# A change to a kernel

A Trainium2 kernel in raw Bass for eight cores. Each change is traced through the code before it is run; then its result is given, and at the end why.

## The inputs

From the reference program:

~~~python
D_MODEL = 2048
BATCH = 1
SEQ = 512
DEPTH = 1
D_RNN = 2048
RNN_BLOCKS = 16
RNN_BLOCK = D_RNN // RNN_BLOCKS
RNN_CONV = 4
LRU_C = 8.0
D_CONV = 2048
CONF_WIDTH = 31
MEM_LEN = 256
XA_HEADS = 4
XA_HEAD_DIM = D_MODEL // XA_HEADS
N_KEYS = 128
N_EXPERTS = N_KEYS * N_KEYS
PEER_HEADS = 8
PEER_KEY_DIM = 128
PEER_HALF = PEER_KEY_DIM // 2
PEER_TOPK = 16
PEER_HK = PEER_HEADS * PEER_TOPK
PEER_TOKEN_BLOCK = 128
DN_ALPHA = (2 * DEPTH) ** 0.25
DN_BETA = (8 * DEPTH) ** -0.25
LN_EPS = 1e-5
IN_WIDTH = 2 * D_RNN + 2 * D_CONV + 2 * D_MODEL
IN_SPLITS = (D_RNN, 2 * D_RNN, 2 * D_RNN + D_CONV, 2 * D_RNN + 2 * D_CONV, 2 * D_RNN + 2 * D_CONV + D_MODEL)
kernel_name = 'hybrid_rglru_conformer_peer_deepnorm'
~~~

The reference program's inputs, by name, type and shape, before any split over the cores:

~~~text
x: float32 [1, 512, 2048]
mem: float32 [1, 256, 2048]
w_in: float32 [1, 2048, 12288]
b_in: float32 [1, 12288]
rnn_conv_w: float32 [1, 4, 2048]
rnn_conv_b: float32 [1, 2048]
rnn_w_a: float32 [1, 16, 128, 128]
rnn_b_a: float32 [1, 2048]
rnn_w_x: float32 [1, 16, 128, 128]
rnn_b_x: float32 [1, 2048]
rnn_lambda: float32 [1, 2048]
w_rnn_out: float32 [1, 2048, 2048]
conf_dw_w: float32 [1, 31, 2048]
conf_dw_b: float32 [1, 2048]
conf_ln_g: float32 [1, 2048]
conf_ln_b: float32 [1, 2048]
w_conf_out: float32 [1, 2048, 2048]
b_conf_out: float32 [1, 2048]
w_mix_out: float32 [1, 2048, 2048]
ln1_g: float32 [1, 2048]
ln1_b: float32 [1, 2048]
xa_w_q: float32 [1, 2048, 2048]
xa_w_k: float32 [1, 2048, 2048]
xa_w_v: float32 [1, 2048, 2048]
xa_w_o: float32 [1, 2048, 2048]
ln2_g: float32 [1, 2048]
ln2_b: float32 [1, 2048]
peer_w_q: float32 [1, 2048, 1024]
peer_sub_keys: float32 [1, 2, 128, 64]
peer_u: float32 [1, 16384, 2048]
peer_v: float32 [1, 16384, 2048]
ln3_g: float32 [1, 2048]
ln3_b: float32 [1, 2048]
~~~

## The kernel

This version passes the check below. Parts that the changes do not touch are left out, as marked.

~~~python
from contextlib import ExitStack
import concourse.bass as bass
from concourse import mybir
F32 = mybir.dt.float32
F32R = mybir.dt.float32r
U32 = mybir.dt.uint32
ACT = mybir.ActivationFunctionType
ALU = mybir.AluOpType
AX_X = mybir.AxisListType.X
CORES = 8
P = 128
D = 2048
HALF = D // 2
SEQ = 512
OWN = SEQ // CORES
KC = D // P
HK = KC // 2
# ... lines 18 to 20 left out
WIN = 96
HALO = WIN - OWN
# ... lines 23 to 31 left out
_n = 0
for _name, _w in (("b_xr", KC), ("rnn_w", RNN_K * KC), ("rnn_b", KC), ("b_a", KC), ("b_x", KC), ("lam", KC),
                  ("b_gr", KC), ("conf_w", CONF_K * KC), ("conf_b", KC), ("conf_g", KC), ("conf_be", KC)):
    COLS[_name] = _n
    _n += _w
NCOLS = _n
IDENT, PAIRS, ONES, DIAG, STACK = range(5)
# ... lines 39 to 52 stand in the diff
def at(c):
    start = (c % HK) * P + (c // HK) * OWN
    return slice(start, start + OWN)
class Count:
    def __init__(self, sem, known):
        self.sem, self.known, self.values = sem, known, {}
    def mark(self, name):
        assert name not in self.values, name
        self.values[name] = len(self.values) + 1
        return 1
    def at(self, name):
        return self.known[name] if self.known else 1
def mixer_order():
    names = ("cg0", "ca0"), ("cg1", "ca1"), ("gr", "grnn", "gconf", "rnn", "cfo")
    window0, window1, squares = ([(n, k) for n in part for k in range(KC if part is names[2] else HK)] for part in names)
    gr, grnn, gconf, rnn, cfo = (squares[i * KC:(i + 1) * KC] for i in range(5))
    early, late = rnn[:KC - 4], rnn[KC - 4:]
    slots = [window0[:4], window0[4:10], window0[10:], gr[:3] + window1[:4], window1[4:10], window1[10:],
             gr[3:10], gr[10:], grnn[:8], grnn[8:], gconf[:8], gconf[8:],
             early[:7], early[7:] + cfo[:2], cfo[2:9], cfo[9:]]
    return slots, late
SLOTS, REST = mixer_order()
HEAD_ORDER = (0, 2, 1, 3)
# ... lines 76 to 84 stand in the diff
            if i == 1 and c + 1 < KC:
                order.append(("xr", c + 1))
    return order + REST, LATER
def program(nc, dram, known):
    top = ExitStack()
    counts = {}
    with top:
        def sb(name, shape, dt=F32, ctx=top):
            return ctx.enter_context(nc.sbuf_tensor(name, shape, dt))
        def sem(name):
            return top.enter_context(nc.semaphore(name))
# ... lines 96 to 98 left out
        psum = top.enter_context(nc.psum_tensor("psum", [P, 8, BANK], F32))
# ... lines 100 to 109 left out
        ring = [sb(f"ring{i}", [P, D]) for i in range(RING)]
        tm = [sb(f"work{i}", [P, HALF]) for i in range(3)]
        xres = sb("residual", [P, HALF])
        cwin = sb("conf_window", [P, KC * WIN])
        hown = sb("h_own", [P, HALF])
        actx = ExitStack()
        xc = sb("lru_conv", [P, SEQ], ctx=actx)
        r1 = {i: sb(f"conv{i}", [P, HALF], ctx=actx) for i in range(2)}
# ... lines 118 to 144 stand in the diff
        spread = sb("act_spread", [P, OWN * OWN], ctx=dctx)
        x_rows = sb("x_rows", [P, D], F32R, dctx)
        x2_hi = sb("x2_hi", [P, HALF], F32R, dctx)
        x2_lo = sb("x2_lo", [P, HALF], F32R, dctx)
        pick = sb("pick_row", [P, OWN * QUAD], F32R, dctx)
        s16, i16, best, places, keys_of, wide_e, gate_e, wide_g = (
            [sb(f"pick_{n}{g}", [P, w], ctx=dctx) for g in range(PARTS)] for n, w in (
                ("s16", 2 * TOPK), ("i16", 2 * TOPK), ("best", TOPK), ("place", 2 * TOPK), ("keys", 2 * TOPK),
                ("experts", QUAD), ("exp", TOPK), ("gates", QUAD)))
# ... lines 154 to 156 left out
        gates = sb("expert_gates", [P, OWN], ctx=dctx)
        total = sb("gate_total", [P, 3 * PARTS], ctx=dctx)
        iota_f = sb("iota_f", [P, TOPK], ctx=dctx)
        iota_u = sb("iota_u", [P, TOPK], U32, dctx)
        dots = sb("dots", [P, 2 * OWN], ctx=dctx)
        poly = sb("gelu_poly", [P, OWN], ctx=dctx)
        dctx.close()
        t1, t2, gfm = tm
        sp = [cst[:, k * KC:(k + 1) * KC] for k in range(8)]
        *cst_sum, conf_mean, conf_sd = (cstat[:, k * OWN:(k + 1) * OWN] for k in range(4))
        cwq, keys = cwin[:, 0:HALF], cwin[:, HALF:HALF + 2 * NK]
# ... lines 168 to 172 left out
        xr_bank = psum[:, 0, :]
# ... lines 174 to 177 left out
            v = vec[:, COLS[name] + k * KC:COLS[name] + (k + 1) * KC]
            return v.unsqueeze(2).to_broadcast([P, KC, OWN])
        def by_slot(v):
            return v.rearrange("p (s t) -> p s t", t=OWN)
        V, A, E, G = count("vector_done"), count("scalar_done"), count("tensor_done"), count("pool_done")
        tile_used = count("tile_used")
        loaded = [sem(f"ring_loaded{i}") for i in range(SLOTS_ALL)]
# ... lines 185 to 194 stand in the diff
        order_a, order_b = load_order()
        place, last, nth = {}, {}, {}
# ... lines 197 to 204 stand in the diff
            nth[t] = nth[last[i]] + 1 if i in last else 1
            last[i] = t
        def tile(t):
            return ring[place[t]]
        def in_ring(eng, t):
# ... lines 210 to 216 stand in the diff
                k = int(name[-1])
                for n, start, w in ((OWN, 0, BANK), (HALO, BANK, M)):
                    for b in range(P // n):
                        part = src[k * HALF + b * w:k * HALF + (b + 1) * w]
                        eng.dma_start(dst[b * n:(b + 1) * n, start:start + w], part.unsqueeze(0).to_broadcast([n, w]))\
                           .then_inc(row_in[name], 16)
                return
            src = dram["rows"][ROWS.index(name)]
            for k in range(2):
                eng.dma_start(dst[k * OWN:(k + 1) * OWN, :],
                              src[k * HALF:(k + 1) * HALF].unsqueeze(0).to_broadcast([OWN, HALF]))\
                   .then_inc(row_in[name], 16)
        with nc.Block() as block:
            @block.sync
# ... lines 231 to 258 stand in the diff
                        sp.dma_start(row_pick[:, :], dram["ln_row_pick"]).then_inc(ln_in, 16)
                for t in order_b:
                    load(t)
                    if t == ("pq", 0):
                        sp.dma_start(keys, dram["keys"]).then_inc(keys_in, 16)
                sp.wait_ge(A.sem, A.at("x2_hi"))
                sp.wait_ge(V.sem, V.at("x2_lo"))
                for part, src in enumerate((x2_hi, x2_lo)):
                    for k in range(2):
                        sp.dma_start(x_rows[part * OWN:(part + 1) * OWN, k * HALF:(k + 1) * HALF].bitcast(F32),
                                     src[k * OWN:(k + 1) * OWN, :].bitcast(F32)).then_inc(rows_moved, 16)
                for b in range(2):
                    sp.wait_ge(V.sem, V.at(f"ln3_x{b}"))
                    sp.dma_start(dram["out"][:, b * BANK:(b + 1) * BANK], xres[:, b * BANK:(b + 1) * BANK])\
                      .then_inc(out_sent, 16)
                sp.wait_ge(out_sent, 32)
            @block.gpsimd
# ... lines 276 to 286 stand in the diff
                for g in range(PARTS):
                    pool.memset(wide_e[g][:, :], 0.0).then_inc(G.sem, G.mark(f"wide_e{g}"))
                    pool.memset(wide_g[g][:, :], 0.0).then_inc(G.sem, G.mark(f"wide_g{g}"))
                pool.iota(iota_u[:, :], [[1, TOPK]], base=0, channel_multiplier=0).then_inc(G.sem, G.mark("iota"))
                for g in range(2 * OWN):
                    if g < OWN and g % QUADS == 0:
                        pool.wait_ge(V.sem, V.at(f"rows{g // QUADS}"))
                    if g < SLOTS_ALL:
                        pool.wait_ge(tile_used.sem, tile_used.at(last[g]))
                    else:
                        old = g - SLOTS_ALL
                        if old < OWN:
                            pool.wait_ge(V.sem, V.at(f"dot{old}_1"))
                        else:
                            pool.wait_ge(E.sem, E.at(f"down{old - OWN}"))
                    t = g % OWN
                    pool.indirect_dma_start(ring[g % SLOTS_ALL][:, :], None, dram["peer_u" if g < OWN else "peer_v"],
                                            bass.IndirectOffsetOnAxis(ap=rows[:, t:t + 1], axis=0))\
                        .then_inc(gathered[g % SLOTS_ALL], 16)
            @block.tensor
            def _(pe):
                def square_tile(p, lhs, t, first, last, w=HALF):
                    in_ring(pe, t)
                    for b in range(w // BANK):
                        for k in range(2):
                            lhs_k = lhs[b][k] if isinstance(lhs, list) else lhs
                            ins = pe.matmul(psum[k * OWN:(k + 1) * OWN, 2 * p + b, :], lhs_k,
                                            tile(t)[:, k * w + b * BANK:k * w + (b + 1) * BANK], start=first, stop=last)
                    ins.then_inc(tile_used.sem, tile_used.mark(t))
                def window_tile(t):
                    in_ring(pe, t)
                    for r in range(2):
# ... lines 319 to 331 stand in the diff
                def transposes(name, src, p, halves_of=None):
                    for j in range(HK):
                        if halves_of and j % 4 == 0:
                            pe.wait_ge(V.sem, V.at(f"{halves_of}{j // 4}"))
# ... lines 336 to 365 stand in the diff
                    for to, start, matrix in ((win_own["cg"], 0, IDENT), (win_halo["cg"], BANK, DIAG)):
                        for j in range(to.shape[-1] // P):
                            ins = pe.matmul(to[:, j * P:(j + 1) * P], t2[:, start + j * P:start + (j + 1) * P],
                                            square[matrix], start=True, stop=True)
                    ins.then_inc(E.sem, E.mark(f"T_c{k}"))
                def conf_stat(i):
                    pe.wait_ge(V.sem, V.at(f"conf_sum{i}"))
                    pe.matmul(psum[:, 4 + i, 0:OWN], square[ONES], cst_sum[i], start=True, stop=True)\
                      .then_inc(E.sem, E.mark(f"conf_stat{i}"))
                def lru_out(k):
                    pe.wait_ge(V.sem, V.at("gconf"))
# ... lines 377 to 386 stand in the diff
                        if c == 3 and i == 2:
                            pe.wait_ge(const_in, 16)
                            window_transposes(0)
                        if c == 6 and i == 3:
                            window_transposes(1)
                        if c == 8 and i == 3:
# ... lines 393 to 404 left out
                        elif n == "cfo":
                            pe.wait_ge(V.sem, V.at("conf_out"))
                            square_tile(2, r1[0][:, at(k)], t, k == 0, k == KC - 1)
                        elif n == "rnn":
                            lru_out(k)
                        elif n == "grnn":
# ... lines 411 to 416 left out
                for t in REST:
# ... lines 418 to 429 left out
                def norm(n, bank, p=None):
                    for i, ready in enumerate((V, A)):
                        if p is not None:
# ... lines 433 to 436 left out
                for k in range(KC):
                    square_tile(3, t2[:, at(k)], ("mix", k), k == 0, k == KC - 1)
                    if k in (5, 7, 9, 11):
# ... lines 440 to 444 left out
                        for j in range(4):
                            for m in range(2):
                                c = i * 4 + j
                                ins = pe.transpose(psum[:, 2 * (i % 2) + j // 2, (j % 2) * M + m * P:(j % 2) * M + (m + 1) * P],
                                                   mem[:, m * D + c * P:m * D + (c + 1) * P], square[IDENT])
# ... lines 450 to 489 left out
                def p_mem(g):
                    pe.wait_ge(A.sem, A.at(f"p_t{g}"))
                    for i, taken in enumerate((A, V)):
                        if g:
                            pe.wait_ge(taken.sem, taken.at(f"pm{g - 1}_{i}"))
                        for j in range(HK):
                            c = i * HK + j
                            for m in range(2):
                                ins = pe.matmul(pair(1 + i)[:, j * P:(j + 1) * P], mem[:, m * D + c * P:m * D + (c + 1) * P],
                                                p_t[:, g * M + m * P:g * M + (m + 1) * P], start=m == 0, stop=m == 1)
                        ins.then_inc(E.sem, E.mark(f"pm{g}_{i}"))
                def value_tiles(g):
                    pe.wait_ge(A.sem, A.at(f"pm{g}_0"))
                    pe.wait_ge(V.sem, V.at(f"pm{g}_1"))
                    for r in range(HK):
                        t = ("v", g * HK + r)
                        in_ring(pe, t)
                        for q in range(2):
                            c = 2 * r + q
                            for k in range(2):
                                ins = pe.matmul(psum[k * OWN:(k + 1) * OWN, g, :],
                                                pm_t[:, g * D + c * P + k * OWN:g * D + c * P + (k + 1) * OWN],
                                                tile(t)[:, q * HALF + k * BANK:q * HALF + (k + 1) * BANK],
# ... lines 513 to 544 left out
                def query_tiles(j):
                    for r in range(2):
                        t = ("pq", 2 * j + r)
                        in_ring(pe, t)
                        for q in range(HK):
                            c = HK * r + q
# ... lines 551 to 588 left out
                for n in range(OWN):
# ... lines 590 to 592 left out
                    if n == EARLY_DOTS + 1:
                        by_expert(PARTS - 1, wide_e, "experts", 0)
                        for g in range(PARTS):
                            by_expert(g, wide_g, "gates", 1)
                    t = PARTS * (n % QUADS)
                    for k in range(2):
# ... lines 599 to 601 left out
                        for b in range(2):
                            ins = pe.matmul(psum[:, 2 + 2 * (i % 3) + b, :],
                                            pick[:, t * QUAD:(t + PARTS) * QUAD],
                                            x_rows[:, k * HALF + b * BANK:k * HALF + (b + 1) * BANK],
# ... lines 606 to 611 left out
                for n in range(OWN):
# ... lines 613 to 615 left out
                    pe.wait_ge(gathered[g % SLOTS_ALL], 16 * (g // SLOTS_ALL + 1))
                    for b in range(2):
                        for k in range(2):
                            ins = pe.matmul(psum[k * OWN:(k + 1) * OWN, b, :], spread[:, n * OWN:(n + 1) * OWN],
                                            ring[g % SLOTS_ALL][:, k * HALF + b * BANK:k * HALF + (b + 1) * BANK],
                                            start=n == 0, stop=n == OWN - 1)
                    ins.then_inc(E.sem, E.mark(f"down{n}"))
# ... lines 623 to 634 stand in the diff
                       .then_inc(A.sem, A.mark(f"th_c{k}"))
                def window_in(k):
                    act.wait_ge(E.sem, E.at(f"T_c{k}"))
                    for i, (n, src, w) in enumerate(((OWN, win_own["cg"], BANK), (HALO, win_halo["cg"], M))):
                        to = HALO if n == OWN else 0
                        win = cwin[:, :].rearrange("p (b j h t) -> p b j h t", b=P // n, h=2, t=WIN)
# ... lines 641 to 654 stand in the diff
                    if c:
# ... lines 656 to 664 stand in the diff
                        act.wait_ge(V.sem, V.at(f"own{c - 1}"))
                    act.activation(la[:, :], psum[:, 2, :], ACT.Tanh, bias=half_b[:, c:c + 1], scale=0.5)\
                       .then_inc(A.sem, A.mark(f"thr{c}"))
                    act.activation(ix[:, :], psum[:, 3, :], ACT.Tanh, bias=half_b[:, KC + c:KC + c + 1], scale=0.5)\
                       .then_inc(A.sem, A.mark(f"thi{c}"))
                    act.wait_ge(V.sem, V.at(f"la{c}"))
                    act.activation(tv[:, :], la[:, :], ACT.Tanh, scale=decay[:, c:c + 1])\
                       .then_inc(A.sem, A.mark(f"tanh{c}"))
                    act.activation(sq[:, :], la[:, :], ACT.Exp, scale=decay[:, KC + c:KC + c + 1])\
                       .then_inc(A.sem, A.mark(f"a2{c}"))
                    act.activation(av[:, :], la[:, :], ACT.Exp, scale=decay[:, c:c + 1])\
                       .then_inc(A.sem, A.mark(f"a{c}"))
                    act.wait_ge(V.sem, V.at(f"m2{c}"))
                    act.activation(sq[:, :], sq[:, :], ACT.Sqrt, scale=-1.0).then_inc(A.sem, A.mark(f"root{c}"))
# ... lines 679 to 690 stand in the diff
                act.activation(sp[3], sp[2], ACT.Ln).then_inc(A.sem, A.mark("sp_ln"))
                act.wait_ge(vec_in, 16)
                for c in range(KC):
                    if c == 0:
                        load_row(act, "b_cg0", xres)
                        load_row(act, "b_ca0", gfm)
                    if c in (3, 6):
# ... lines 698 to 704 left out
                    if c == 11:
                        act.wait_ge(V.sem, V.at(f"conv_add1_{CONF_K - 1}"))
                        load_row(act, "b_out", cwq)
                    lru_first(c)
                    if c in (3, 6):
                        window_in(c // 6)
                    if c == 3:
# ... lines 712 to 720 stand in the diff
                    if c == 10:
                        act.wait_ge(V.sem, V.at("grnn"))
                        load_row(act, "b_gconf", xres)
                        act.activation(t1[:, :], t1[:, :], ACT.Tanh, scale=0.5).then_inc(A.sem, A.mark("th_rnn"))
                    if c == 12:
                        act.wait_ge(V.sem, V.at("gconf"))
                        act.dma_start(xres[:, :], dram["x_own"]).then_inc(res_in, 16)
# ... lines 728 to 736 left out
                    if c + 1 < KC and (c + 1) % GATE_PAIR == 0:
# ... lines 738 to 750 left out
                for i in (0, 2):
                    act.wait_ge(E.sem, E.at(f"T_mem{i}"))
                    act.activation(mem_t[:, i * 4 * M:(i + 1) * 4 * M], pair(0), ACT.Copy)\
# ... lines 754 to 776 left out
                def probs_in(g):
                    act.wait_ge(E.sem, E.at(f"T_p{g}"))
                    act.activation(p_t[:, g * M:(g + 1) * M], psum[:, 6 + g, 0:M], ACT.Copy)\
                       .then_inc(A.sem, A.mark(f"p_t{g}"))
                def p_mem_in(g):
                    act.wait_ge(E.sem, E.at(f"pm{g}_0"))
                    act.activation(pm_t[:, g * D:g * D + HALF], pair(1), ACT.Copy).then_inc(A.sem, A.mark(f"pm{g}_0"))
# ... lines 784 to 796 left out
                act.wait_ge(tile_used.sem, tile_used.at(("v", HK - 1)))
# ... lines 798 to 804 left out
                act.activation(x2_hi[:, :], xres[:, :], ACT.Copy).then_inc(A.sem, A.mark("x2_hi"))
                act.activation(pick[:, :].rearrange("p (t m) -> p t m", m=QUAD),
                               square[STACK][:, 0:OWN].unsqueeze(2).to_broadcast([P, OWN, QUAD]), ACT.Copy)\
                   .then_inc(A.sem, A.mark("pick"))
                act.wait_ge(tile_used.sem, tile_used.at(("pq", HK - 1)))
                act.activation(t1[:, P:BANK], psum[:, 3, P:], ACT.Copy).then_inc(A.sem, A.mark("pq_tm_others"))
                act.wait_ge(E.sem, E.at("T_pq_others"))
                act.activation(pq_fm[:, P:BANK], psum[:, 5, P:], ACT.Copy).then_inc(A.sem, A.mark("pq_fm_others"))
# ... lines 813 to 818 left out
                    g = slice(i * QUADS, (i + 1) * QUADS)
                    act.activation(poly[:, g], poly[:, g], ACT.Tanh, scale=GELU_C).then_inc(A.sem, A.mark(f"gelu{i}"))
                act.wait_ge(A.sem, A.at("root_table2"))
                act.activation(stat[:, 7:8], eps[:, :], ACT.Sqrt).then_inc(A.sem, A.mark("root_table3"))
                norm("ln3", 2, xres[:, :], t1[:, :])
            @block.vector
            def _(dve):
# ... lines 826 to 835 stand in the diff
                    if k:
                        dve.wait_ge(E.sem, E.at("T_c0"))
                    dve.wait_ge(tile_used.sem, tile_used.at((f"ca{k}", HK - 1)))
                    for n, to, row in (("cg", t1, xres), ("ca", t2, gfm)):
                        dve.tensor_tensor(to[:, 0:BANK], win_own[n], row[:, 0:BANK], ALU.add)\
                           .then_inc(V.sem, V.mark(f"{n}{k}_own"))
                        dve.tensor_tensor(to[:, BANK:BANK + M], win_halo[n], row[:, BANK:BANK + M], ALU.add)\
                           .then_inc(V.sem, V.mark(f"{n}{k}"))
                    dve.wait_ge(V.sem, V.at(f"ca{k}"))
                    dve.wait_ge(A.sem, A.at(f"th_c{k}"))
# ... lines 846 to 852 stand in the diff
                        dve.wait_ge(G.sem, G.at("pad"))
                    dve.scalar_tensor_tensor(xp[:, RNN_K - 1:], xr_bank, col("b_xr", c), mask[:, :],
                                             ALU.add, ALU.mult).then_inc(V.sem, V.mark(f"xp{c}"))
                def lru_conv(c):
                    for k in range(1, RNN_K):
                        if k == 1:
                            dve.wait_ge(V.sem, V.at(f"xp{c}"))
                            dve.wait_ge(A.sem, A.at(f"conv{c}_0"))
                        else:
# ... lines 862 to 874 stand in the diff
                def weights_of(name, h, k=0):
                    v = vec[:, COLS[name] + k * KC:COLS[name] + (k + 1) * KC]
                    return v.rearrange("p (j h) -> p j h", h=2)[:, :, h].unsqueeze(2).to_broadcast([P, HK, OWN])
                def tap(h, k):
                    if k == 0:
                        dve.wait_ge(A.sem, A.at(f"cwin{h}_1"))
                    src = win[:, :, k + 2:k + 2 + OWN].rearrange("p (j h) t -> p j h t", h=2)[:, :, h, :]
# ... lines 882 to 885 left out
                def lru_second(c, taps):
# ... lines 887 to 890 left out
                    dve.scalar_tensor_tensor(ix[:, :], ix[:, :], 1.0, xc[:, :], ALU.add, ALU.mult)\
# ... lines 892 to 902 left out
                    if c < HK:
                        dve.tensor_copy(hown[:, at(c)], la[:, SEQ - OWN:]).then_inc(V.sem, V.mark(f"own{c}"))
                    else:
                        dve.scalar_tensor_tensor(hown[:, at(c)], la[:, SEQ - OWN:], 0.5, gfm[:, at(c)], ALU.mult, ALU.mult)\
                           .then_inc(V.sem, V.mark(f"own{c}"))
                def spread_t(v):
                    return v.unsqueeze(1).to_broadcast([P, KC, OWN])
                def second_bank(name, dst, p, scale=None):
                    if scale is None:
                        ins = dve.tensor_copy(dst[:, BANK:2 * BANK], psum[:, 2 * p + 1, :])
# ... lines 913 to 925 stand in the diff
                own(dve.scalar_tensor_tensor(ab, lam, -1.0, lam, ALU.mult, ALU.max), "sp_abs")
                dve.wait_ge(A.sem, A.at("sp_exp"))
                own(dve.tensor_scalar(w, e, 1.0, None, ALU.add), "sp_w")
                own(dve.tensor_scalar(a1, w, -1.0, None, ALU.add), "sp_1")
                own(dve.tensor_scalar(a2, a1, 0.0, None, ALU.is_equal), "sp_2")
                own(dve.tensor_tensor(a1, a1, a2, ALU.add), "sp_3")
# ... lines 932 to 943 left out
                taps = list(TAPS)
                for c in range(KC):
# ... lines 946 to 959 left out
                    if c == 12:
                        dve.wait_ge(tile_used.sem, tile_used.at(("gconf", KC - 1)))
                        dve.wait_ge(row_in["b_gconf"], 32)
                        dve.tensor_tensor(t2[:, :], pair(3), xres[:, :], ALU.add).then_inc(V.sem, V.mark("gconf"))
                        dve.wait_ge(A.sem, A.at("conf_sq"))
                        dve.tensor_reduce(cst_sum[1], r1[1][:, :].rearrange("p (s t) -> p t s", t=OWN), AX_X, ALU.add)\
# ... lines 966 to 974 stand in the diff
                        b = by_slot(r1[0][:, :])
                        own(dve.tensor_tensor(b, b, spread_t(conf_sd), ALU.mult), "conf_scaled")
                        own(dve.tensor_tensor(b, b, slots_of("conf_g"), ALU.mult), "conf_gain")
                        dve.tensor_tensor(b, b, slots_of("conf_be"), ALU.add).then_inc(V.sem, V.mark("conf_affine"))
                    if c == 8:
                        for t in mine[:3]:
# ... lines 981 to 989 left out
                    if c == 8:
# ... lines 991 to 994 left out
                        dve.wait_ge(V.sem, V.at(f"own{HK - 1}"))
# ... lines 996 to 998 left out
                    if c == 11:
                        dve.wait_ge(E.sem, E.at("conf_stat0"))
                        own(dve.tensor_copy(conf_mean, psum[:, 4, 0:OWN]), "conf_mean")
                        dve.tensor_tensor(by_slot(r1[0][:, :]), by_slot(r1[0][:, :]), spread_t(conf_mean), ALU.subtract)\
# ... lines 1003 to 1069 left out
                def p_mem_in(g):
                    dve.wait_ge(E.sem, E.at(f"pm{g}_1"))
                    dve.tensor_copy(pm_t[:, g * D + HALF:(g + 1) * D], pair(2)).then_inc(V.sem, V.mark(f"pm{g}_1"))
# ... lines 1073 to 1092 left out
                dve.tensor_tensor(x2_lo[:, :], xres[:, :], x2_hi[:, :].bitcast(F32), ALU.subtract)\
# ... lines 1094 to 1100 left out
                def top16(name, searches):
                    for k in range(2):
                        for what in ("max", "index", "drop"):
                            if k and what == "drop":
                                continue
                            for n, (first, rest, s_out, i_out) in enumerate(searches):
# ... lines 1107 to 1110 left out
                                elif what == "index":
# ... lines 1112 to 1116 left out
                def pick_experts(g):
# ... lines 1118 to 1134 left out
                    own(dve.tensor_copy(places[g][:, :], place_u[g][:, :]), f"place{g}")
# ... lines 1136 to 1156 left out
                def expert_gates(g):
# ... lines 1158 to 1161 left out
                    for k in range(2):
                        half = slice(k * OWN, (k + 1) * OWN)
                        dve.tensor_scalar(wide_g[g][half, k * TOPK:(k + 1) * TOPK], gate_e[g][half, :], inverse[half, :], 0.5,
                                          ALU.mult, ALU.mult)\
                           .then_inc(V.sem, V.mark(f"gates{g}" if k else f"gates_first{g}"))
                for g in range(PARTS - 1):
                    pick_experts(g)
                for t in range(OWN):
                    if t == EARLY_DOTS:
# ... lines 1171 to 1174 left out
                        dve.tensor_copy(gates[:, :], psum[:, 1, 0:OWN]).then_inc(V.sem, V.mark("gates_t"))
                    dve.wait_ge(gathered[t % SLOTS_ALL], 16 * (t // SLOTS_ALL + 1))
                    for k in range(2):
# ... lines 1178 to 1181 left out
                        dve.scalar_tensor_tensor(junk[k][:, :], ring[t % SLOTS_ALL][:, k * HALF:(k + 1) * HALF], 1.0,
# ... lines 1183 to 1185 left out
                    if t % QUADS == QUADS - 1:
# ... lines 1187 to 1194 left out
                        own(dve.tensor_tensor(d, d, gates[:, g], ALU.mult), f"gated{i}")
# ... lines 1196 to 1207 left out
def kernel(**inputs):
# ... lines 1209 to 1212 left out
    def natural(w):
        return np.ascontiguousarray(w).reshape(-1, P, D)
    def halves(w):
        return np.ascontiguousarray(w.reshape(-1, 2, P, HALF).transpose(0, 2, 1, 3)).reshape(-1, P, D)
    def by_group(w):
        return np.ascontiguousarray(w.reshape(HK, 2, P, 2, 2, BANK).transpose(4, 0, 2, 1, 3, 5)).reshape(-1, P, D)
    def by_heads(w):
        return np.ascontiguousarray(w.reshape(2, HK, P, 2, 4, P).transpose(4, 0, 2, 1, 3, 5)).reshape(-1, P, D)
# ... lines 1221 to 1224 left out
    def by_slot(v):
        return v.reshape(-1, 2, HK, P).transpose(3, 0, 2, 1).reshape(P, -1)
    w_xr, w_gr, w_ca, w_cg, w_grnn, w_gconf = (a["w_in"][0][:, i * D:(i + 1) * D] for i in range(6))
    b_xr, b_gr, b_ca, b_cg, b_grnn, b_gconf = (a["b_in"][0][i * D:(i + 1) * D] for i in range(6))
# ... lines 1229 to 1235 left out
    shared = {
        "xr": w_xr.reshape(KC, P, KC, P).transpose(2, 1, 0, 3).reshape(KC, P, D),
        "cg0": halves(w_cg[:, :HALF]), "cg1": halves(w_cg[:, HALF:]),
        "ca0": halves(w_ca[:, :HALF]), "ca1": halves(w_ca[:, HALF:]),
# ... lines 1240 to 1243 left out
        "gates_w": np.concatenate([a["rnn_w_a"][0], a["rnn_w_x"][0]], axis=2).reshape(KC // GATE_PAIR, GATE_PAIR, P, 2 * P)
        .transpose(0, 2, 1, 3).reshape(KC // GATE_PAIR, P, GATES),
        "vecs": vecs, "keys": keys,
        "rows": np.stack([b_cg, b_ca, b_grnn, b_gconf, a["b_conf_out"][0]]),
        "ln_rows": np.stack([a[n][0].reshape(2, HALF) for n in ("ln1_g", "ln1_b", "ln2_g", "ln2_b", "ln3_g", "ln3_b")])
        .reshape(2 * NLN, HALF),
# ... lines 1250 to 1253 left out
    x = np.concatenate([np.zeros((SEQ - OWN, D), np.float32), a["x"][0]])
# ... lines 1255 to 1257 left out
    for n in range(CORES):
        window = x[n * OWN:n * OWN + SEQ]
        real = (np.arange(SEQ) >= SEQ - OWN * (n + 1)).astype(np.float32)
        diag = np.zeros((P, P), np.float32)
        np.fill_diagonal(diag, np.tile(real[-WIN:-OWN], P // HALO))
        stack = np.zeros((P, P), np.float32)
        stack[np.arange(P), token] = 1.0
        consts = np.concatenate([eye, (token[:, None] == token[None]).astype(np.float32) / D,
                                 np.full((P, P), 1.0 / D, np.float32), diag, stack], axis=1)
        pieces = features(window).reshape(P, 4, D).transpose(1, 0, 2)
        own = window[-OWN:].reshape(OWN, 2, HALF).transpose(1, 0, 2).reshape(P, HALF)
        maps.append({**shared, "xw": np.ascontiguousarray(pieces),
                     "mask": real[None],
                     "x_own": np.ascontiguousarray(own), "consts": consts})
    def build(known):
        nc = bacc.Bacc("TRN2", target_bir_lowering=False, num_devices=CORES)
        dram = {n: nc.dram_tensor(f"d_{n}", v.shape, F32, kind="ExternalInput").ap() for n, v in maps[0].items()}
        dram["out"] = nc.dram_tensor("out", (P, HALF), F32, kind="ExternalOutput").ap()
        return nc, program(nc, dram, known)
    _, known = build(None)
    nc, _ = build(known)
    r = run(nc, [{f"d_{n}": v for n, v in m.items()} for m in maps], core_ids=list(range(CORES)))
    out = [r.results[n]["out"].reshape(2, OWN, HALF).transpose(1, 0, 2).reshape(OWN, D) for n in range(CORES)]
    return np.concatenate(out).reshape(1, SEQ, D)
~~~

## The check

Each version is built for the chip and then run in the instruction-level simulator with its race detector on. The run must end, and the outputs must be finite and agree with the reference within bounds. A version can fail by a data race, a semaphore race, a deadlock, NaN or inf, wrong values, a read of memory that it has not written, or a refusal by the build. The simulator fills memory that was never written with NaN and refuses most reads of bytes that still belong to an earlier tile.

## Change 1, to the kernel above

~~~diff
--- before.py
+++ after.py
@@ -39,14 +39,12 @@
 ROWS = ("b_cg", "b_ca", "b_grnn", "b_gconf", "b_out")
 LN_ROWS = ("g1", "be1", "g2", "be2", "g3", "be3")
 NLN = len(LN_ROWS)
-RING, MORE = 7, 6
-SLOTS_ALL = RING + MORE
+RING = SLOTS_ALL = 13
 PARTS = PHH
 QUADS = OWN // PARTS
 QUAD = P // PARTS
 GATE_PAIR = 2
 GATES = GATE_PAIR * 2 * P
-ROOM = 3200
 EARLY_DOTS = 8
 TAPS = [(h, k) for h in range(2) for k in range(CONF_K)]
 TAP_SLOTS = dict(zip(range(3, 11), (6, 9, 9, 7, 9, 6, 8, 8)))
@@ -76,9 +74,8 @@
 HEAD_CHUNKS = [hd * HC + k for hd in HEAD_ORDER for k in range(HC)]
 LATER = [(n, k) for n in ("mix", "q") for k in range(KC)] + [("k", c) for c in HEAD_CHUNKS]
 LATER += [(n, k) for n in ("v", "xo", "pq") for k in range(HK if n == "pq" else KC)]
-MORE_FROM = REST[0]
 def load_order():
-    order = [("xw", 0), ("xr", 0), ("xw", 1), ("xw", 2), ("xw", 3)]
+    order = [("xr", 0)]
     for c, tiles in enumerate(SLOTS):
         for i, t in enumerate(tiles):
             order.append(t)
@@ -118,27 +115,19 @@
         xp = sb("lru_padded", [P, RNN_K - 1 + SEQ], ctx=actx)
         la, ix, av, tv, sq = (sb(f"lru_{n}", [P, SEQ], ctx=actx) for n in ("la", "ix", "a", "tanh", "root"))
         gw = sb("lru_gates", [P, GATES], ctx=actx)
-        gw_hi, gw_lo = (sb(f"lru_gates_{n}", [P, 2 * P], F32R, actx) for n in ("hi", "lo"))
-        xc_hi, xc_lo = (sb(f"lru_conv_{n}", [P, SEQ], F32R, actx) for n in ("hi", "lo"))
         mask = sb("mask", [P, SEQ], ctx=actx)
         cst = sb("softplus", [P, 8 * KC], ctx=actx)
         cstat = sb("conf_stats", [P, 4 * OWN], ctx=actx)
-        x96 = sb("x_window", [P, KC * WIN], ctx=actx)
-        w_hi = [sb(f"w_hi{i}", [P, HALF], F32R, actx) for i in range(2)]
-        w_lo = [sb(f"w_lo{i}", [P, HALF], F32R, actx) for i in range(2)]
-        x_hi = sb("x_hi", [P, KC * SEQ], F32R, actx)
-        x_lo = sb("x_lo", [P, KC * SEQ], F32R, actx)
+        x = sb("x_window", [P, KC * SEQ], ctx=actx)
         actx.close()
         bctx = ExitStack()
         mem_t = sb("mem_t", [P, KC * M], ctx=bctx)
         qk_pm = sb("qk_pm", [P, KC * M], ctx=bctx)
         probs = sb("probs", [P, 2 * M], ctx=bctx)
         p_t = sb("probs_t", [P, 2 * M], ctx=bctx)
-        sb("room", [P, ROOM], ctx=bctx)
         ln_rows = sb("norm_rows", [2 * NLN, HALF], ctx=bctx)
         row_pick = sb("norm_row_pick", [2 * NLN, NLN * P], ctx=bctx)
         mem = sb("mem", [P, 2 * D], ctx=bctx)
-        ring += [sb(f"ring{RING + i}", [P, D], ctx=bctx) for i in range(MORE)]
         bctx.close()
         qk_t, pm_t = [qk_pm[:, i * HALF:(i + 1) * HALF] for i in range(HEADS)], qk_pm
         dctx = ExitStack()
@@ -185,10 +174,8 @@
         vec_in, const_in, mask_in, ln_in, out_sent = (
             sem(n) for n in ("vec_in", "const_in", "mask_in", "norm_rows_in", "out_sent"))
         gw_in = sem("gates_in")
-        x96_made = sem("x_window_made")
-        xr_half = sem("lru_input_half")
-        x_hi_made, x_lo_made = sem("x_hi_made"), sem("x_lo_made")
-        w_hi_made, w_lo_made = sem("w_hi_made"), sem("w_lo_made")
+        x_in = [sem(f"x_window_in{q}") for q in range(4)]
+        xr_made = sem("lru_input_made")
         row_in = {n: sem(f"in_{n}") for n in ("b_cg0", "b_cg1", "b_ca0", "b_ca1") + ROWS[2:]}
         row_names = ROWS[:2]
         res_in, mem_in, keys_in, rows_moved = sem("res_in"), sem("mem_in"), sem("keys_in"), sem("x_rows_in")
@@ -197,8 +184,6 @@
         before = {}
         turn = list(range(RING))
         for t in order_a + order_b:
-            if t == MORE_FROM:
-                turn = list(range(RING, SLOTS_ALL)) + turn
             i = turn.pop(0)
             turn.append(i)
             place[t], before[t] = i, last.get(i)
@@ -210,7 +195,7 @@
             eng.wait_ge(loaded[place[t]], 16 * nth[t])
         gathered = [sem(f"gathered{i}") for i in range(SLOTS_ALL)]
         def xown(k):
-            return x96[:, (k + 1) * WIN - OWN:(k + 1) * WIN]
+            return x[:, (k + 1) * SEQ - OWN:(k + 1) * SEQ]
         def load_row(eng, name, dst):
             if name[:-1] in row_names:
                 src = dram["rows"][ROWS.index(name[:-1])]
@@ -231,28 +216,27 @@
             def _(sp):
                 def load(t):
                     old = before[t]
-                    if old is None:
-                        if place[t] >= RING:
-                            sp.wait_ge(xr_half, 2 * KC)
-                    elif old[0] == "xw":
-                        sp.wait_ge(x_lo_made, old[1] + 1)
-                        sp.wait_ge(x96_made, old[1] + 1)
-                    elif old[0] == "xr":
-                        sp.wait_ge(w_lo_made, 2 * old[1] + 2)
-                    else:
+                    if old and old[0] == "xr":
+                        sp.wait_ge(xr_made, old[1] + 1)
+                    elif old:
                         sp.wait_ge(tile_used.sem, tile_used.at(old))
                     n = dram[t[0]].shape[-1]
                     sp.dma_start(tile(t)[:, 0:n], dram[t[0]][t[1]]).then_inc(loaded[place[t]], 16)
+                def load_x(q):
+                    sp.dma_start(x[:, q * D:(q + 1) * D], dram["xw"][q]).then_inc(x_in[q], 16)
+                load_x(0)
                 for t in order_a:
                     load(t)
-                    if t == ("xw", 3):
+                    if t == ("xr", 0):
+                        for q in range(1, 4):
+                            load_x(q)
                         sp.dma_start(vec[:, :], dram["vecs"]).then_inc(vec_in, 16)
                         sp.dma_start(mask[:, :], dram["mask"].to_broadcast([P, SEQ])).then_inc(mask_in, 16)
                         sp.dma_start(gw[:, :], dram["gates_w"][0]).then_inc(gw_in, 16)
                     if t == ("xr", 1):
                         sp.dma_start(consts[:, :], dram["consts"]).then_inc(const_in, 16)
                     if t == ("rnn", KC - 1):
-                        sp.wait_ge(xr_half, 2 * KC)
+                        sp.wait_ge(xr_made, KC)
                         sp.dma_start(mem[:, :].rearrange("p (m n) -> p m n", m=2),
                                      dram["mem"].rearrange("(m p) n -> p m n", p=P)).then_inc(mem_in, 16)
                         sp.dma_start(ln_rows[:, :], dram["ln_rows"]).then_inc(ln_in, 16)
@@ -276,11 +260,6 @@
             def _(pool):
                 pool.memset(eps[:, :], EPS).then_inc(G.sem, G.mark("eps"))
                 pool.memset(xp[:, 0:RNN_K - 1], 0.0).then_inc(G.sem, G.mark("pad"))
-                for q in range(4):
-                    in_ring(pool, ("xw", q))
-                    pool.tensor_copy(x96[:, q * 4 * WIN:(q + 1) * 4 * WIN].rearrange("p (k t) -> p k t", t=WIN),
-                                     tile(("xw", q))[:, :].rearrange("p (k t) -> p k t", t=SEQ)[:, :, SEQ - WIN:])\
-                        .then_inc(x96_made, 1)
                 pool.wait_ge(V.sem, V.at("o_tm"))
                 pool.wait_ge(A.sem, A.at("o_tm"))
                 pool.memset(spread[:, :], 0.0).then_inc(G.sem, G.mark("spread"))
@@ -319,13 +298,14 @@
                         k = 2 * t[1] + r
                         for b in range(2):
                             for g in range(OWN // HALO):
-                                to, own = b * OWN + g * HALO, x96[:, k * WIN + (1 + g) * HALO:k * WIN + (2 + g) * HALO]
+                                to = b * OWN + g * HALO
+                                own = x[:, (k + 1) * SEQ - OWN + g * HALO:(k + 1) * SEQ - OWN + (g + 1) * HALO]
                                 pe.matmul(win_own[t[0][:2]][to:to + HALO, :], own,
                                           tile(t)[:, r * HALF + b * BANK:r * HALF + (b + 1) * BANK],
                                           start=k == 0, stop=k == KC - 1, tile_position=(0, to))
                         for b in range(P // HALO):
                             ins = pe.matmul(win_halo[t[0][:2]][b * HALO:(b + 1) * HALO, :],
-                                            x96[:, k * WIN:k * WIN + HALO],
+                                            x[:, (k + 1) * SEQ - WIN:(k + 1) * SEQ - OWN],
                                             tile(t)[:, r * HALF + b * M:r * HALF + (b + 1) * M],
                                             start=k == 0, stop=k == KC - 1, tile_position=(0, b * HALO))
                     ins.then_inc(tile_used.sem, tile_used.mark(t))
@@ -336,30 +316,25 @@
                         ins = pe.transpose(psum[:, 2 * p + j // 4, (j % 4) * P:(j % 4 + 1) * P],
                                            src[:, j * P:(j + 1) * P], square[IDENT])
                     ins.then_inc(E.sem, E.mark(f"T_{name}"))
-                def xr(c, s):
+                def xr(c):
+                    in_ring(pe, ("xr", c))
                     if c:
                         pe.wait_ge(V.sem, V.at(f"xp{c - 1}"))
-                    pe.wait_ge(w_lo_made, 2 * c + s + 1)
-                    for k in range(HK):
-                        kk = s * HK + k
+                    for k in range(KC):
                         if c == 0 and k % 4 == 0:
-                            pe.wait_ge(x_lo_made, kk // 4 + 1)
-                        wh, wl = w_hi[s][:, k * P:(k + 1) * P], w_lo[s][:, k * P:(k + 1) * P]
-                        xh, xl = x_hi[:, kk * SEQ:(kk + 1) * SEQ], x_lo[:, kk * SEQ:(kk + 1) * SEQ]
-                        pe.matmul(xr_bank, wh, xh, start=kk == 0, stop=False)
-                        pe.matmul(xr_bank, wh, xl, start=False, stop=False)
-                        ins = pe.matmul(xr_bank, wl, xh, start=False, stop=kk == KC - 1)
-                    ins.then_inc(xr_half, 1)
+                            pe.wait_ge(x_in[k // 4], 16)
+                        ins = pe.matmul(xr_bank, tile(("xr", c))[:, k * P:(k + 1) * P], x[:, k * SEQ:(k + 1) * SEQ],
+                                        start=k == 0, stop=k == KC - 1)
+                    ins.then_inc(xr_made, 1)
                 def lru_gates(c):
-                    pe.wait_ge(V.sem, V.at(f"gw_lo{c}"))
-                    pe.wait_ge(V.sem, V.at(f"xc_lo{c}"))
+                    pe.wait_ge(gw_in, 16 * (c // GATE_PAIR + 1))
+                    pe.wait_ge(V.sem, V.at(f"conv{c}_3"))
                     if c:
                         pe.wait_ge(A.sem, A.at(f"thi{c - 1}"))
+                    start = c % GATE_PAIR * 2 * P
                     for j in range(2):
-                        wh, wl = gw_hi[:, j * P:(j + 1) * P], gw_lo[:, j * P:(j + 1) * P]
-                        pe.matmul(psum[:, 2 + j, :], wh, xc_hi[:, :], start=True, stop=False)
-                        pe.matmul(psum[:, 2 + j, :], wh, xc_lo[:, :], start=False, stop=False)
-                        ins = pe.matmul(psum[:, 2 + j, :], wl, xc_hi[:, :], start=False, stop=True)
+                        ins = pe.matmul(psum[:, 2 + j, :], gw[:, start + j * P:start + (j + 1) * P], xc[:, :],
+                                        start=True, stop=True)
                     ins.then_inc(E.sem, E.mark(f"gates{c}"))
                 def window_transposes(k):
                     pe.wait_ge(V.sem, V.at(f"c{k}"))
@@ -377,10 +352,7 @@
                     pe.wait_ge(V.sem, V.at("r_first" if k < HK else f"own{k}"))
                     square_tile(3, hown[:, at(k)], ("rnn", k), k == 0, k == KC - 1)
                 for c in range(KC):
-                    xr(c, 0)
-                    xr(c, 1)
-                    if c == 0:
-                        pe.wait_ge(x96_made, 4)
+                    xr(c)
                     if c == 12:
                         conf_stat(1)
                     for i, t in enumerate(SLOTS[c]):
@@ -623,12 +595,6 @@
                 norm(3, 2)
             @block.scalar
             def _(act):
-                def w_his(c, s):
-                    in_ring(act, ("xr", c))
-                    if c:
-                        act.wait_ge(xr_half, 2 * c + s - 1)
-                    act.activation(w_hi[s][:, :], tile(("xr", c))[:, s * HALF:(s + 1) * HALF], ACT.Copy)\
-                       .then_inc(w_hi_made, 1)
                 def window_tanh(k):
                     act.wait_ge(V.sem, V.at(f"cg{k}"))
                     act.activation(t1[:, 0:BANK + M], t1[:, 0:BANK + M], ACT.Tanh, scale=0.5)\
@@ -641,14 +607,8 @@
                         act.activation(win[:, :, :, k, to:to + n],
                                        src.rearrange("p (j b t) -> p b j t", b=P // n, t=n),
                                        ACT.Copy, scale=0.5).then_inc(A.sem, A.mark(f"cwin{k}_{i}"))
-                def gates_hi(c):
-                    act.wait_ge(gw_in, 16 * (c // GATE_PAIR + 1))
-                    if c:
-                        act.wait_ge(E.sem, E.at(f"gates{c - 1}"))
-                    start = c % GATE_PAIR * 2 * P
-                    act.activation(gw_hi[:, :], gw[:, start:start + 2 * P], ACT.Copy).then_inc(A.sem, A.mark(f"gw_hi{c}"))
                 def load_gates(c):
-                    act.wait_ge(V.sem, V.at(f"gw_lo{c - 1}"))
+                    act.wait_ge(E.sem, E.at(f"gates{c - 1}"))
                     act.dma_start(gw[:, :], dram["gates_w"][c // GATE_PAIR]).then_inc(gw_in, 16)
                 def lru_first(c):
                     act.wait_ge(V.sem, V.at(f"xp{c}"))
@@ -656,9 +616,6 @@
                         act.wait_ge(V.sem, V.at(f"ix{c - 1}"))
                     act.activation(xc[:, :], xp[:, 0:SEQ], ACT.Identity, scale=col("rnn_w", c),
                                    bias=col("rnn_b", c)).then_inc(A.sem, A.mark(f"conv{c}_0"))
-                    gates_hi(c)
-                    act.wait_ge(V.sem, V.at(f"conv{c}_3"))
-                    act.activation(xc_hi[:, :], xc[:, :], ACT.Copy).then_inc(A.sem, A.mark(f"xc_hi{c}"))
                 def lru_second(c):
                     act.wait_ge(E.sem, E.at(f"gates{c}"))
                     if c:
@@ -679,12 +636,6 @@
                 def first_bank(name, dst, p, scale=1.0):
                     act.activation(dst[:, 0:BANK], psum[:, 2 * p, :], ACT.Copy, scale=scale)\
                        .then_inc(A.sem, A.mark(name))
-                for q in range(4):
-                    in_ring(act, ("xw", q))
-                    act.activation(x_hi[:, q * D:(q + 1) * D], tile(("xw", q))[:, :], ACT.Copy).then_inc(x_hi_made, 1)
-                    if q == 0:
-                        for s in range(2):
-                            w_his(0, s)
                 act.wait_ge(V.sem, V.at("sp_abs"))
                 act.activation(sp[0], sp[1], ACT.Exp, scale=-1.0).then_inc(A.sem, A.mark("sp_exp"))
                 act.wait_ge(V.sem, V.at("sp_w"))
@@ -712,9 +663,6 @@
                         act.wait_ge(V.sem, V.at("ca0"))
                         load_row(act, "b_cg1", xres)
                         load_row(act, "b_ca1", gfm)
-                    if c + 1 < KC:
-                        w_his(c + 1, 0)
-                        w_his(c + 1, 1)
                     if c == 8:
                         act.wait_ge(V.sem, V.at("gr_arg"))
                         act.activation(xres[:, :], xres[:, :], ACT.Tanh, scale=GELU_C).then_inc(A.sem, A.mark("gr_tanh"))
@@ -826,10 +774,6 @@
                 def own(ins, name):
                     ins.then_inc(V.sem, V.mark(name))
                     dve.wait_ge(V.sem, V.at(name))
-                def w_los(c, s):
-                    dve.wait_ge(w_hi_made, 2 * c + s + 1)
-                    dve.tensor_tensor(w_lo[s][:, :], tile(("xr", c))[:, s * HALF:(s + 1) * HALF],
-                                      w_hi[s][:, :].bitcast(F32), ALU.subtract).then_inc(w_lo_made, 1)
                 def window_gate(k):
                     for n in ("b_cg", "b_ca"):
                         dve.wait_ge(row_in[f"{n}{k}"], 16 * (P // OWN + P // HALO))
@@ -846,7 +790,7 @@
                     dve.scalar_tensor_tensor(t2[:, 0:BANK + M], t1[:, 0:BANK + M], 1.0, t2[:, 0:BANK + M], ALU.add, ALU.mult)\
                        .then_inc(V.sem, V.mark(f"c{k}"))
                 def lru_first(c):
-                    dve.wait_ge(xr_half, 2 * c + 2)
+                    dve.wait_ge(xr_made, c + 1)
                     if c:
                         dve.wait_ge(V.sem, V.at(f"conv{c - 1}_3"))
                     else:
@@ -862,13 +806,6 @@
                             dve.wait_ge(V.sem, V.at(f"conv{c}_{k - 1}"))
                         dve.scalar_tensor_tensor(xc[:, :], xp[:, k:k + SEQ], col("rnn_w", k * KC + c), xc[:, :],
                                                  ALU.mult, ALU.add).then_inc(V.sem, V.mark(f"conv{c}_{k}"))
-                    start = c % GATE_PAIR * 2 * P
-                    dve.wait_ge(A.sem, A.at(f"gw_hi{c}"))
-                    dve.tensor_tensor(gw_lo[:, :], gw[:, start:start + 2 * P], gw_hi[:, :].bitcast(F32), ALU.subtract)\
-                       .then_inc(V.sem, V.mark(f"gw_lo{c}"))
-                    dve.wait_ge(A.sem, A.at(f"xc_hi{c}"))
-                    dve.tensor_tensor(xc_lo[:, :], xc[:, :], xc_hi[:, :].bitcast(F32), ALU.subtract)\
-                       .then_inc(V.sem, V.mark(f"xc_lo{c}"))
                 win = cwin[:, :].rearrange("p (s t) -> p s t", t=WIN)
                 def by_half(v, h):
                     return v.rearrange("p (j h t) -> p j h t", h=2, t=OWN)[:, :, h, :]
@@ -913,13 +850,6 @@
                     else:
                         ins = dve.tensor_scalar(dst[:, BANK:2 * BANK], psum[:, 2 * p + 1, :], scale, None, ALU.mult)
                     ins.then_inc(V.sem, V.mark(name))
-                for q in range(4):
-                    dve.wait_ge(x_hi_made, q + 1)
-                    dve.tensor_tensor(x_lo[:, q * D:(q + 1) * D], tile(("xw", q))[:, :],
-                                      x_hi[:, q * D:(q + 1) * D].bitcast(F32), ALU.subtract).then_inc(x_lo_made, 1)
-                    if q == 0:
-                        for s in range(2):
-                            w_los(0, s)
                 dve.wait_ge(vec_in, 16)
                 lam = vec[:, COLS["lam"]:COLS["lam"] + KC]
                 e, ab, w, lw, a1, a2, a3, a4 = sp
@@ -966,9 +896,6 @@
                            .then_inc(V.sem, V.mark("conf_sum1"))
                     lru_first(c)
                     lru_conv(c)
-                    if c + 1 < KC:
-                        w_los(c + 1, 0)
-                        w_los(c + 1, 1)
                     if c == 12:
                         dve.wait_ge(A.sem, A.at("conf_sd"))
                         own(dve.reciprocal(conf_sd, conf_sd), "conf_rstd")
~~~

### Trace

**Step 1. The hunks, in order.**
- Constants: `RING = SLOTS_ALL = 13` replaces 7 plus 6. `ROOM` goes.
- `load_order`: the `xw` tiles leave the ring, and `("xr", 0)` is first. `MORE_FROM` goes.
- Allocation in actx: the hi/lo tensors and x96 go, and `x` [P, 8192] arrives.
- Allocation in bctx: `sb("room", ...)` and the six late rings go.
- Semaphores: `x_in[0..3]` and `xr_made` replace six older ones.
- `turn` has no splice, and `xown` reads `x`.
- SP: `load` has new waits, `load_x` is new, and the mem load waits `xr_made` 16.
- Pool: the x96 copies go.
- PE: window operands come from `x`, `xr(c)` is one pass, and gates are one fp32 matmul each into banks 2 and 3.
- Scalar: `w_his`, `gates_hi` and the xc_hi and x_hi copies go. `load_gates` waits on PE.
- Vector: `w_los`, gw_lo, xc_lo and x_lo go, and `lru_first` waits `xr_made` c+1.

**Step 2. Space.** Rings: 13 × 8 KiB = 104 KiB. Work, residual, conf_window and h_own: 12+4+6+4 = 26 KiB. actx: xc 2, conv 8, xp 2, five lru tensors 10, gw 2, mask 2, cst 0.5, cstat 1, x 32, together 59.5 KiB. vec is 704 columns (2.75 KiB) and consts 2.5 KiB. That is about 195 KiB plus small unseen tensors, below the roughly 208 KiB usable that the Trainium skill gives on its SBUF page. bctx needs 59 KiB, so it fits too.

**Step 3. First trips of the input path.** SP issues `load_x(0)`, xr0, then x quarters 1 to 3. Quarter q holds 2048 columns, which is four chunks of 512. PE at c=0 waits `x_in[k // 4]` at k=0,4,8,12, so chunk k is covered. Each semaphore has one DMA, and 16 means landed. Window tiles of slot 0 follow xr(0) on PE, after all four waits, so deleting the wait on `x96_made` leaves no hole.

**Step 4. Window slices.** `x[:, (k+1)*SEQ - WIN:(k+1)*SEQ - OWN]` is 32 columns for the halo. The own groups g=0,1 begin at (k+1)*512-64 and -32. For k=15 the last slice ends at 8192, inside `x`. The shapes match the old 96-wide form.

**Step 5. Does xr reuse its bank or tile early?** `xr(c)` waits `xp{c-1}` before starting bank 0, and Vector waits `xr_made, c + 1` before reading it. The ring slot of an xr tile is reused after `sp.wait_ge(xr_made, old[1] + 1)`. At c=0 that is 1 and at c=15 it is 16. The increments come from the last matmul of each pass, and the skill's TensorE page has matmuls finish in program order. Scalar and Vector no longer read those tiles. The bank is held.

**Step 6. The gates.** PE waits `gw_in` 16*(c//2+1): 16 at c=0,1, 64 at c=7, 128 at c=15. `load_gates(c)` waits `gates{c-1}`, the last reader of the old pair. xc needs `conv{c}_3`. Its overwrite by Scalar at c+1 waits `ix{c}`, which follows the tanh of the gates and so the matmuls. All operands are fp32 on both sides, so no dtype mix appears.

**Step 7. Ring order.** With turn 0..12, every slot is cycled, and gathers 0..12 wait `last[g]`. An xr tile's reuse waits only for PE work that precedes the new tile in load order, 13 places earlier. No cycle appears.

**Step 8. Do the mem loads hit live `x`?** Byte offsets from the common base of actx and bctx: mem_t 0, qk_pm 16384, probs 32768, p_t 34816, norm_rows 36864, norm_row_pick 40960, mem 44032 to 60416. `x` starts near 28 KiB, so the last three lie inside it. SP waits `xr_made, KC`. The last x readers outside xr are the gconf tiles of slots 10 and 11, before xr(15) on PE. Matmul order makes 16 cover them. This is safe.

**Step 9. What did `room` separate?** It took 12800 bytes, from 36864 to 49664, ahead of norm_rows. dctx opens after `bctx.close()` at the same base. Its offsets: spread 64*64*4 = 16384; x_rows 8192, to 24576; x2_hi to 28672; x2_lo to 32768. For pick, `wide_g` is indexed `k * TOPK:(k + 1) * TOPK` for k=0,1, so QUAD is at least 32. The slices of `places`, the 128 rows and eight heads in two halves agree with PARTS = 4 and QUAD = 32. pick is 64*32*4 = 8192 bytes, from 32768 to 40960.

Before the change norm_rows sat at 49664, above pick. Now norm_rows is 36864 to 40960, entirely inside pick. Continuing: s16 40960 to 41472, i16 to 41984, best to 42240, place to 42752, keys to 43264, experts to 43776, exp to 44032, gates to 44544. These cover norm_row_pick, 40960 to 44032.

**Step 10. Is anything in norm_rows read after those writes?** The rows hold g1, be1, g2, be2, g3 and be3, loaded once by SP at `("rnn", KC - 1)` through `ln_in`. PE ends with `norm(3, 2)`, after the `down` loop. Scalar ends with `norm("ln3", 2, xres[:, :], t1[:, :])`. The body of PE's `norm` is left out, but the only printed source of the third pair is norm_rows with norm_row_pick. Scalar writes all of `pick[:, :]` on 128 partitions right after `x2_hi`, long before. Pool also writes `memset(wide_e[g])` at 43264, inside selectors 4 and 5 (43008 to 44032), and Vector later writes expert numbers there.

So the last gain and bias would be products of overwritten selectors and copies of the 0/1 pick pattern.

**Step 11. Is that a race first?** PE consumes pick in the dots matmuls, before `norm(3, 2)`, and `by_expert` consumes the wide tensors before it too. The ln2 pair uses selectors 2 and 3 (41984 to 43008), and pick is written only after x2 exists. The early wide_e memset starts at 43264, above them. wide_g at 44032 touches mem, whose reads precede `o_tm`. The writes are thus ordered against the reads. The bytes were written and are finite, so neither NaN nor an unwritten read follows.

**Step 12. Weighing.** The input path, gates and ring waits hold. The removed `room` is the fault: the pick pattern lands on the norm rows on every schedule, before the ln3 gain and bias are used. A stale-data refusal is less likely, as these are plain SBUF tensors at overlapping addresses. The forecast is that the run ends with finite outputs scaled and shifted wrongly by the last norm.

Verdict before the run: it gives wrong values (chance of passing: 6 in 100).

### Result

The version read memory that it had not written, or went out of bounds.

~~~text
RuntimeError: Attempt to read data for sbuf tensor norm_row_pick (id: 51) accessed memory that's potentially conflicting with
  - pick_keys2 (line 90, 
~~~

## Trying a fix

Steps 9 and 10 found it: with `room` gone, selector 4 of `norm_row_pick` starts at offset 43008, exactly where `pick_keys2` starts. The message, cut after `(line 90, `, refuses that read. Both norm tensors must lie above `dctx`; placing them behind `mem` needs no padding.

~~~diff
--- before.py
+++ after.py
@@ -126,7 +126,7 @@
         probs = sb("probs", [P, 2 * M], ctx=bctx)
         p_t = sb("probs_t", [P, 2 * M], ctx=bctx)
+        mem = sb("mem", [P, 2 * D], ctx=bctx)
         ln_rows = sb("norm_rows", [2 * NLN, HALF], ctx=bctx)
         row_pick = sb("norm_row_pick", [2 * NLN, NLN * P], ctx=bctx)
-        mem = sb("mem", [P, 2 * D], ctx=bctx)
         bctx.close()
         qk_t, pm_t = [qk_pm[:, i * HALF:(i + 1) * HALF] for i in range(HEADS)], qk_pm
~~~

`mem` takes 36864 to 53248 and the norm tensors end at 60416, so the total stays the same. The kernel before the change kept its norm rows at 49664, so `dctx` likely ends below that. The new risk is that pick tensors now overlay more of `mem`; their writes follow `o_tm` or `x2_hi`, after the last matmul on `mem`. All three loads still land inside the dead `x`. A second hidden fault remains possible. Chance of passing: 87 in 100.

The patched version passed the check.

The run confirms that moving both norm tensors behind `mem` cures the refused read; the patched version was not run on a chip. It adds no wait and keeps the whole change. "Both norm tensors must lie above `dctx`" is too strong: any bytes left unwritten until the last norm would do. That `mem` is dead before the pick writes, and where `dctx` ends, rested partly on left-out lines.

## Why change 1 failed

The rule comes from the check's text together with the message: most reads of bytes that another tensor has taken over are refused, this one among them, though the new bytes are written and finite. `bctx` and `dctx` reuse one base, so an unused tensor in one of them can be what keeps a later read safe. Before the change `sb("room", [P, ROOM], ctx=bctx)` did that; the six late rings did not, since they stood after `mem`.

A chip would be harmed too (not run; this rests partly on the left-out body of `norm`). The code overwrites the selectors, and `pick` covers all of `norm_rows`, before the last norm reads them, so gain and bias come out wrong.

The trace in hindsight. Steps 9 and 10 found the overlap, and the decisive byte ranges recount correctly. Two steps then named the wrong failure. Step 11 says "The bytes were written and are finite, so neither NaN nor an unwritten read follows", which looks only at whether bytes were ever written. Step 12 says "A stale-data refusal is less likely, as these are plain SBUF tensors at overlapping addresses". It assumed, without checking, that the ownership rule does not cover tensors from `nc.sbuf_tensor`; the check's printed text makes no such exception. The refusal stops the run at the first such read, so no output is ever compared, and it had to be ranked ahead of wrong values. The patched version passed with only the order of three allocations altered, so no second fault that this check reports lay behind the overlap.

To carry over. When a tensor, even an unused one, is removed, resized or moved in an allocation scope whose bytes a later scope reuses, lay both scopes out in bytes and look for a tensor still read after the later writes. If one overlaps, forecast the simulator's ownership refusal ahead of wrong values.
